# A change to a kernel

A Trainium2 kernel in raw Bass. Each change is traced through the code before it is run; then its result is given, and at the end why.

## The inputs

From the reference program:

~~~python
D_MODEL = 1024
BATCH = 1
SEQ = 256
DEPTH = 2
NSA_HEADS = 8
NSA_GROUPS = 2
NSA_HPG = NSA_HEADS // NSA_GROUPS
NSA_DK = 64
NSA_DV = 64
CMP_BLOCK = 32
CMP_STRIDE = 16
SLC_BLOCK = 64
N_SELECT = 16
WINDOW = 512
MLA_HEADS = 8
MLA_NOPE = 64
MLA_ROPE = 32
MLA_V = 64
MLA_Q_RANK = 384
MLA_KV_RANK = 256
ROPE_THETA = 10000.0
D_FF = 2816
N_MOD = 9
Q_BLOCK = 128
NORM_EPS = 1e-6
IN_SPLITS = (
    NSA_HEADS * NSA_DK,
    NSA_GROUPS * NSA_DK,
    NSA_GROUPS * NSA_DV,
    NSA_GROUPS * NSA_DK,
    NSA_GROUPS * NSA_DV,
    NSA_GROUPS * NSA_DK,
    NSA_GROUPS * NSA_DV,
    3 * NSA_HEADS,
    MLA_Q_RANK,
    MLA_KV_RANK,
    MLA_ROPE,
    2 * D_MODEL,
)
IN_TOTAL = sum(IN_SPLITS)
N_MIXERS = 2
N_A_LAYERS = (DEPTH + 1) // 2
N_B_LAYERS = DEPTH // 2
RMS_EPS = 1e-6
LRU_WIDTH = D_MODEL
LRU_HEADS = 4
LRU_BLOCK = LRU_WIDTH // LRU_HEADS
CONV_WIDTH = 4
LRU_C = 8.0
RWKV_HEAD = 64
RWKV_HEADS = D_MODEL // RWKV_HEAD
DECAY_LORA = 64
AAA_LORA = 64
GATE_LORA = 128
def setup_inputs(seed=0):
    out = dict(first_inputs(seed))
    for name, value in second_inputs(seed + 1).items():
        if name != "x":
            out[name + "_2"] = value
    return out
def setup_inputs(seed=0):
    import zlib
    import numpy as np
    out = dict(_drawn_inputs(seed))
    spreads = {}
    factors = {'cmpk_pe': 3.374,
     'mla_q_norm': 8.0,
     'mla_kv_norm': 5.332,
     'a_conv_b_2': 2.81,
     'a_gate_b_2': 8.0,
     'b_w1_2': 8.0,
     'b_w2_2': 8.0,
     'b_a0_2': 2.907,
     'b_a1_2': 2.999,
     'b_a2_2': 3.08,
     'b_gn_b_2': 33.685,
     'a_b_in_2': 3.126,
     'b_gn_g_2': 2.667}
    for name, (base, spread) in spreads.items():
        noise = np.random.default_rng([zlib.crc32(name.encode()), seed]).standard_normal(out[name].shape)
        drawn = base * np.exp(spread * noise) if base else spread * noise
        out[name] = __import__('jax').numpy.asarray(drawn.astype(out[name].dtype))
    for name, factor in factors.items():
        out[name] = (out[name] * factor).astype(out[name].dtype)
    return out
~~~

## The kernel

This version passes the check below. Parts that the changes do not touch are left out, as marked.

~~~python
import numpy as np
import concourse.bass as bass
from concourse import mybir
from contextlib import ExitStack
F32 = mybir.dt.float32
F32R = mybir.dt.float32r
ALU = mybir.AluOpType
ACT = mybir.ActivationFunctionType
AX = mybir.AxisListType
P = 128
D = 1024
S = 256
KD = D // P
QT = S // P
DEPTH = 2
# ... lines 16 to 19 left out
GROUPS = 2
HPG = HEADS // GROUPS
# ... lines 22 to 26 left out
QH = NOPE + ROPE
# ... lines 28 to 45 left out
HEAP = 112 * 256
TILES = 8
CW = TILES * P
# ... lines 49 to 65 left out
    turn = np.zeros((P, S))
# ... lines 67 to 110 left out
class Halves:
# ... lines 112 to 114 left out
        return self.both[:, i]
# ... lines 116 to 122 stand in the diff
          "kk_a": "kk", "key_copied": "key_tok", "key_swapped": "key_tok", "exp_before": "exp_plus", "inv_t_copied": "y_inv"}
# ... lines 124 to 127 left out
def t_bank(n, q):
# ... lines 129 to 134 stand in the diff
    def __init__(self, nc, ctx, seen):
# ... lines 136 to 143 left out
    def did(self, name, key, also=(), by=1):
        kind = "bank_filled" if name.endswith("_raw") else SHARED.get(name, name)
        self.counts[kind] = self.counts.get(kind, 0) + by
        for event in ((name, key), *also):
            assert event not in self.events, event
            self.events[event] = (kind, self.counts[kind], self.taken)
        return self.sem(kind), by
    def of(self, name, key):
        if self.seen is None:
            return self.sem("first_writing"), 1
        sem, count, taken = self.seen[(name, key)]
        if (name, key) in self.events:
            taken = self.events[(name, key)][2]
        if not self.fixed:
            self.taken = max(self.taken, taken)
        return self.sem(sem), count
def program(nc, dram, out, seen, stream):
    ctx = ExitStack()
    with ctx:
        led = Ledger(nc, ctx, seen)
        did, of = led.did, led.of
        order = []
        kinds, split_no = [], {}
        def ahead(taken):
            free, taken = taken % 1 > 0, int(taken)
# ... lines 169 to 177 left out
        def sb(name, shape, dtype=F32):
# ... lines 179 to 190 left out
        consts = sb("consts", [P, CONST_W])
# ... lines 192 to 197 stand in the diff
        nmax = sb("nmax", [P, 4, HPG])
# ... lines 199 to 205 left out
        heap = sb("heap", [P, HEAP])
        free = [0]
        def take(n):
            free[0] += n
            assert free[0] <= HEAP, free
            return heap[:, free[0] - n:free[0]]
# ... lines 212 to 226 left out
        latent_cols = take((KQ + KKV) * S)
        latent_n = latent_cols.rearrange("p (k t) -> p k t", t=S)
        cmp_prob_t = latent_cols[:, 0:GROUPS * HPG * P].rearrange("p (g j k q) -> p g j k q", g=GROUPS, j=HPG, k=1)
# ... lines 230 to 235 stand in the diff
        key_tok = take(QT * 2 * ROPE).rearrange("p (t c) -> p t c", t=QT)
        kcc = take(CMP_STRIDE)
# ... lines 238 to 243 stand in the diff
        gu = scores[:, :, :, :].rearrange("p a (b m) t -> p (a b) m t", m=2)
# ... lines 245 to 252 left out
        free[0] = 0
        slot = [tall() for _ in range(HEAP // (KD * S))]
        def slots(a, n, off=0):
            return heap[:, a * KD * S + off:a * KD * S + off + n]
        mem_n = slot[0]
        t_out, t_sq = slot[11], slot[12]
        UW = S + CONV - 1
        y_br = slot[1]
        u_pad = slots(2, KD * UW).rearrange("p (k t) -> p k t", t=UW)
        conv, rg, ig, decay, th, lru_b, lru_h = slot[4:11]
        conv_hl = halves("conv", 9 * KD * S)
# ... lines 264 to 270 stand in the diff
        up2 = slots(9, KD * S).rearrange("p (a m t) -> p a m t", m=2, t=S)
        def by_head(i, n=1):
            return slots(i, n * KD * S).rearrange("p (q h m t) -> p q h m t", q=QT, h=RH, m=n)
# ... lines 274 to 299 left out
        SUM_A, SUM_B, SUM_C, PART, SUM_X, ROOT, RSTD, RSTD_X, RX2, RX4 = range(10)
# ... lines 301 to 325 left out
        def vec(name, i=0, n=1):
            a = VEC_AT[name][0]
            return vecs[:, a + i:a + i + n]
# ... lines 329 to 335 left out
        def cols(b, w=S, at=0):
            return bank[:, b, at:at + w]
        ident, ones, eps = const("ident"), const("ones"), const("eps")
        UNITS, PV = [], []
# ... lines 340 to 368 left out
        ADA_FIRST = [seg * KD + k for k in range(KD) for seg in (1, 0)]
        slot_of = {}
        held = {}
        block = ctx.enter_context(nc.Block())
# ... lines 373 to 380 stand in the diff
                sp.dma_start(ring[:, n % RING, 0:w], dram[name][i][:, 0:w]).then_inc(
                    led.sem(f"weights_in_{n % RING}"), 16)
            for j in range(KD // 2):
                sp.wait_ge(*of("x_added", ((DEPTH - 1, 5), 2 * j + 1)))
                sp.dma_start(out[:, 2 * j:2 * j + 2, :], X[:, 2 * j:2 * j + 2, :]).then_inc(
                    *did("out_stored", j, by=16))
            sp.wait_ge(*of("out_stored", KD // 2 - 1))
        @block.tensor
        def _(pe):
            led.taken, led.fixed = 0, True
            readers = {}
            def refill(*banks):
                for b in banks:
                    for event in readers.pop(b, ()):
                        pe.wait_ge(*of(*event))
# ... lines 396 to 415 left out
            def arrived(name, i, w=CW):
                n = take_chunk(name, i, w, "whole")
                pe.wait_ge(led.sem(f"weights_in_{n % RING}"), 16 * (n // RING + 1))
                return ring[:, n % RING, 0:w], ("weights_used", n)
            def mm(o, w, r, first, last):
                return nc.tensor.matmul(o, w, r, start=first, stop=last)
            def hold(b, n):
                refill(b)
                for _ in range(n):
                    mm(cols(b, P), ident, ident, True, True)
            turn = [0]
            def next_bank(n=4):
                turn[0] += 1
                b = (turn[0] - 1) % n
                refill(b)
                return b
            def ada_take(chunks):
                for i in chunks:
                    slot_of[i] = take_chunk("w_ada", i, CW, "ada")
# ... lines 435 to 439 left out
            def squares_sum(n, k, kn, tts=range(QT)):
                if k == 0:
                    refill(4, 5)
                pe.wait_ge(*of("squares", (n, k)))
                src = sq if isinstance(n, int) else t_sq
                for t in tts:
                    mn = mm(bank[:, 4 + t, 0:1], src[:, k, t * P:(t + 1) * P], ones[:, 0:1],
                            k == 0, k == kn - 1)
# ... lines 448 to 472 stand in the diff
                        f = (KD - 1) * part
                        if n in JOINED:
                            hold(7, 2)
                        if part:
                            pe.wait_ge(*of(SUM_DONE[what], (n, f)))
                        else:
                            pe.wait_ge(*of("sum_added", (n, what, KD - 2)))
# ... lines 480 to 482 left out
                mn.then_inc(*did("square_sums", n))
                readers[4] = readers[5] = [("mix_sums", n)]
            def spread_two(n, n2):
                for m, which, b in ((n, RSTD, 6), (n2, RSTD_X, 7)):
# ... lines 487 to 492 stand in the diff
                        pe.wait_ge(*of("rroot", m))
                        for t in range(QT):
                            mn = mm(cols(b, P, t * P), mix_stat[:, which, t:t + 1].broadcast_to((P, P)), ident,
                                    True, True)
                        all_used()
                        mn.then_inc(*did("rstd", m))
                        readers[b] = [("rstd_read", m)]
# ... lines 500 to 505 stand in the diff
                w, *used = cut(name, i)
                b = next_bank() if b is None else b
                for k in range(KD):
                    mn = mm3(cols(b), w, k, [part[:, k, :] for part in x], k == 0, k == KD - 1)
                mn.then_inc(*did(*done, also=used))
                readers[b] = readers_of
                held[done] = b
            def project_wide(name, i, x, done, readers_of, b):
# ... lines 514 to 517 left out
                mn.then_inc(*did(*done, also=used))
                readers[b] = readers_of
            def project_wide_first(items, x, ready, after=()):
# ... lines 521 to 526 stand in the diff
                    for w, *used, done, readers_of, b in took:
                        mn = mm_wide(b, w, k, x, k, k == 0, k == KD - 1)
                        if k == KD - 1:
                            mn.then_inc(*did(*done, also=used))
# ... lines 531 to 546 left out
            def down(name, i0, x, kt, hidden, s, norm, reader="residual", ffn=None):
# ... lines 548 to 550 left out
                for f in range(KD):
                    ada_step(ffn, KF + f)
                    b = next_bank()
                    for k in range(kt):
# ... lines 555 to 569 left out
                        elif ends:
                            mn.then_inc(*did("chunk_used", (s, m), also=ends))
                    readers[b] = [(reader, (s, f))]
                    held["down_raw", (s, f)] = b
                if isinstance(norm, int) and norm < 6:
                    squares_of_two(norm)
                else:
                    if norm == (1, 1):
                        mem_key(1, KD - 2, 7, 0, 4)
                    mix_sums(norm, 0 if norm == (1, 1) else 6)
            def ffn(s, l, which, norm, next_norm):
                spread(norm)
                def items(f):
                    return [(which + "_gate", l * KF + f, ("gate_raw", (s, f)), [("gate_up", (s, f))],
                             pair_bank(2 * f)),
# ... lines 585 to 591 stand in the diff
                    ada_step(s, 0)
# ... lines 593 to 601 left out
            def mix(l, s, norm, next_norm):
# ... lines 603 to 841 left out
                for c in range(4):
                    for name, x, first in (("w_a", oa_hl, 0), ("w_b", ob_hl, 2)):
# ... lines 844 to 848 left out
                        for e in range(2):
# ... lines 850 to 854 left out
                            mn.then_inc(*did(name + "_raw", (l, f), also=used if e else []))
# ... lines 856 to 876 stand in the diff
                            f = 2 * h + e
                            if f % 4 == 0:
                                w, *used = cut("a_gate_w", (g * KD + f) // 4)
# ... lines 880 to 896 left out
            def mem_key(i, f, b, k0, k1):
# ... lines 898 to 900 left out
                w, used = key_chunk[0]
                for k in range(k0, k1):
                    if (i, f) == (0, 0):
                        pe.wait_ge(*of("normed2", ("mem", k)))
                    mn = mm(cols(b), w[:, k * P:(k + 1) * P], mem_n[:, k, :], k == 0, k == KD - 1)
                if k1 == KD:
# ... lines 907 to 928 stand in the diff
# ... lines 929 to 931 left out
                for q in range(QT):
                    refill(4 + 2 * q, 5 + 2 * q)
                    for h in range(MH):
                        for k in range(2):
                            pe.wait_ge(*of("mem_q", (i, 2 * h + k)))
                            mn = mm(bank[:, 4 + 2 * q + h // 2, (h % 2) * S:(h % 2 + 1) * S],
                                    q2[:, 2 * h + k, q * P:(q + 1) * P], k2[:, 2 * h + k, :],
# ... lines 939 to 945 stand in the diff
                    for h in range(MH):
                        for k in range(QT):
                            c = (h % 2) * S + k * P
                            mn = nc.tensor.transpose(bank[:, 4 + 2 * q + h // 2, c:c + P],
                                                     sc2[:, q, h, k * P:(k + 1) * P], ident)
# ... lines 951 to 958 stand in the diff
                    pe.wait_ge(*of("mem_prob_t_b", (i, q)))
# ... lines 960 to 966 stand in the diff
                hold(7, 9)
# ... lines 968 to 1277 left out
        def _(dve):
# ... lines 1279 to 1281 left out
            def work_ahead(upto):
                led.fixed = True
                for n in range(worked[0], upto):
                    worked[0] = n + 1
                    if kinds[n] == "cut":
                        j = split_no[n]
                        dve.wait_ge(*of("weight_upper", j))
                        V.tensor_tensor(w_lo[:, n % RING, :], ring[:, n % RING, :],
                                        w_hi[:, j % SPLITS, :].bitcast(F32), ALU.subtract).then_inc(
                            *did("weight_lower", j))
                    elif kinds[n] == "ada":
                        i = order[n][1]
                        half = 0.5 if i // KD % NMOD in (2, 8) else 1.0
                        if n == 0:
                            dve.wait_ge(*of("c_act", 0))
                            dve.wait_ge(*of("bias_half", 0))
                        dve.wait_ge(led.sem(f"weights_in_{n % RING}"), 16 * (n // RING + 1))
                        w = ring[:, n % RING, :]
                        V.tensor_tensor_reduce(w, w, c_rows[:, :], half, vec("b_ada", i), ALU.mult, ALU.add,
                                               mod[:, i:i + 1]).then_inc(
                            *did("ada_mod", i, also=[("weights_used", n)]))
                led.fixed = False
            def due(name, key):
                event = of(name, key)
                if not starting[0]:
                    work_ahead(ahead(int(led.taken)))
                return event
            def modulated(*chunks):
                for i in chunks:
                    work_ahead(slot_of[i] + 1)
                    dve.wait_ge(*of("ada_mod", i))
# ... lines 1313 to 1323 left out
            def rstd(n, w=QT):
                dve.wait_ge(*due("root", n))
                V.reciprocal(root[:, 2, 0:w], root[:, 1, 0:w]).then_inc(*did("rroot", n))
# ... lines 1327 to 1484 left out
            def step(ins, also=()):
                link[0] += 1
                ins.then_inc(*did("dve_chain", link[0], also=also))
                dve.wait_ge(*due("dve_chain", link[0]))
# ... lines 1489 to 1495 stand in the diff
            V.tensor_scalar(lam[:, 0, :], lam[:, 0, :], 0.0, None, ALU.max)
            V.tensor_tensor(lam[:, 3, :], vec("final_norm", 0, KD), vec("ln", 0, KD), ALU.mult).then_inc(
# ... lines 1498 to 1516 left out
                    V.scalar_tensor_tensor(mem_n[:, k, :], mem_n[:, k, :], vec("mem_norm", k), cols(4), ALU.mult,
                                           ALU.mult).then_inc(
                        *did("normed2", ("mem", k), also=[("rstd_read", "mem")] if k == KD - 1 else []))
# ... lines 1520 to 1617 left out
            def recurrent(i):
# ... lines 1619 to 1628 left out
                for k in range(KD):
# ... lines 1630 to 1635 left out
                    for tap in range(1, CONV):
                        step(V.scalar_tensor_tensor(conv[:, k, :], u_pad[:, k, tap:tap + S],
                                                    vec("conv_w", tap * KD + k), conv[:, k, :],
                                                    ALU.mult, ALU.add),
# ... lines 1640 to 1647 stand in the diff
                    V.tensor_tensor(ig[:, k, :], ig[:, k, :], conv[:, k, :], ALU.mult).then_inc(
                        *did("i_conv", k))
                for k in range(KD):
                    dve.wait_ge(*due("lru_tanh", k))
# ... lines 1652 to 1821 left out
                    V.tensor_tensor(of_heads(lak, n), ps[:, 1, 0], mask("before"), ALU.mult).then_inc(
                        *did("mats_part", (n, 0)))
# ... lines 1824 to 1916 left out
        def _(act):
# ... lines 1918 to 1920 left out
            def work_ahead(upto):
                led.fixed = True
                for n in range(worked[0], upto):
                    worked[0] = n + 1
                    if kinds[n] == "cut":
                        j = split_no[n]
                        act.wait_ge(led.sem(f"weights_in_{n % RING}"), 16 * (n // RING + 1))
                        if j >= SPLITS:
                            act.wait_ge(*of("cut_used", j - SPLITS))
                        A.activation(w_hi[:, j % SPLITS, :], ring[:, n % RING, :], ACT.Copy).then_inc(
                            *did("weight_upper", j))
                led.fixed = False
            def due(name, key):
                event = of(name, key)
                if not starting[0]:
                    work_ahead(ahead(led.taken))
                return event
# ... lines 1938 to 1945 left out
            def squares(n, ready):
# ... lines 1947 to 1952 left out
            def root_of(n, counts=(D,)):
                act.wait_ge(*due("square_sums", n))
                for c, cnt in enumerate(counts):
                    A.activation(root[:, 1, 2 * c:2 * c + 2], bank[:, 4:6, c], ACT.Sqrt, scale=1.0 / cnt, bias=eps
                                 ).then_inc(*did("root_part", (n, c), also=[("root", n)] * (c == len(counts) - 1)))
            def mix_root(n, what, ready):
# ... lines 1959 to 1966 stand in the diff
                    A.activation(xn[:, k, :], xn[:, k, :], ACT.Identity, bias=sh(k)).then_inc(
# ... lines 1968 to 1974 stand in the diff
                            act.wait_ge(*due("hidden_lower", (s, f - 4)))
                        b = pair_bank(2 * f)
                        A.activation(gu[:, f % 4], bank[:, b:b + 2, S:2 * S], ACT.Copy).then_inc(
                            *did("gate_up_half", (s, f)))
                    if s == 0 and f == 8:
                        act.dma_start(attn_consts, dram["attn_consts"]).then_inc(
                            *did("attn_consts_in", 0, by=16))
                        act.dma_start(w2[:, :, :], dram["w2"]).then_inc(*did("w2_in", 0, by=16))
# ... lines 1983 to 1986 left out
                    if f >= 2:
# ... lines 1988 to 1993 stand in the diff
                    A.activation(wk[:, i, :], cols(held["in_raw", (l, i)]), ACT.Square).then_inc(*did("squares", (("m", l), i)))
                for i in range(2, 4):
                    act.wait_ge(*due("in_raw", (l, 5 + i)))
                    A.activation(kv_t[:, i, :], cols(held["in_raw", (l, 5 + i)]), ACT.Copy).then_inc(*did("kv_attn", (l, i)))
# ... lines 1998 to 2092 left out
                for part in range(1, len(GATE_PARTS)):
# ... lines 2094 to 2110 stand in the diff
                    shift(n, lambda k: mods(l, 3 * s3, k))
# ... lines 2112 to 2140 left out
            def recurrent(i):
                for f in LRU_ORDER:
                    if f >= KD:
                        evac("lru_in_raw", f, u_pad[:, f - KD, CONV - 1:], "lru_in", ACT.Identity,
                             bias=vec("b_in", f))
                        k = f - KD - 1
                        if k >= 0:
                            upper(conv_hl, k, conv[:, k, :], ("conv", k), ("conv_upper", k))
# ... lines 2149 to 2155 stand in the diff
                             bias=vec("gate_b", g * KD + f))
                act.wait_ge(*due("lam", 0))
                act.wait_ge(*due("lru_gate", (0, KD - 1)))
                for k in range(KD):
                    A.activation(decay[:, k, :], rg[:, k, :], ACT.Exp, scale=lam[:, 3, k:k + 1]).then_inc(
                        *did("lru_decay", k))
                    A.activation(th[:, k, :], rg[:, k, :], ACT.Tanh, scale=lam[:, 2, k:k + 1]).then_inc(
                        *did("lru_tanh", k))
                keys(i, range(2))
                for k in range(KD):
                    act.wait_ge(*due("lru_mult_sq", k))
                    A.activation(lru_b[:, k, :], lru_b[:, k, :], ACT.Sqrt).then_inc(*did("lru_mult", k))
# ... lines 2168 to 2172 left out
                mixed((i, 0), (i, 1), ln(i, 1), lambda f: vec("b_out", f))
            def keys(i, fs=range(KD)):
# ... lines 2175 to 2180 stand in the diff
                act.wait_ge(*due("rstd_x", (i, 2)))
                for q in range(QT):
                    act.wait_ge(*due("mem_neg_max", (i, q)))
                    for h in range(MH):
                        A.activation(sc2[:, q, h, :],
# ... lines 2186 to 2196 stand in the diff
                                 bank[:, 4 + 2 * q, :].rearrange("p (j k q) -> p j k q", j=2, k=2),
                                 ACT.Copy).then_inc(*did("mem_prob_t_a", (i, q)))
                for q in range(QT):
                    act.wait_ge(*due("mem_out_raw", (i, q)))
                    A.activation(o2_hl[0][:, :, q * P:(q + 1) * P],
                                 bank[:, 2 * q:2 * q + 2, :].rearrange("p b (f q) -> p (b f) q", f=4),
                                 ACT.Copy).then_inc(*did("mem_out_upper", (i, q)))
# ... lines 2204 to 2220 left out
            def delta_mixer(i):
                act.dma_start(delta_consts[:, :], dram["delta_consts"]).then_inc(
                    *did("delta_consts_in", 0, by=16))
                def part(j, k):
                    A.activation(xs_t[j][:, k, :], xn[:, k, :], ACT.Identity,
                                 scale=vecs[:, mu_rest + {3: 1, 4: 4, 5: 5}[j] * KD + k:][:, 0:1]).then_inc(
# ... lines 2227 to 2291 left out
            def delta_core():
# ... lines 2293 to 2311 left out
                for q in range(QT):
                    act.wait_ge(*due("pu_raw", q))
                    A.activation(head_units(q, 0), solved_banks(q, 0), ACT.Copy).then_inc(*did("pu_front", q))
                for cs, bs in (((0, 1), (0, 1)), ((2, 3), (6, 7))):
                    act.wait_ge(*due("own_raw", cs))
                    for c, b in zip(cs, bs):
                        A.activation(xn[:, :, c * CH:(c + 1) * CH],
# ... lines 2319 to 2325 stand in the diff
                due("rstd", n)
            def entered_upper(n, n2, gain):
                for k in range(KD):
# ... lines 2329 to 2331 left out
                    A.activation(xn_hl[0][:, k, :], X[:, k, :], ACT.Identity, scale=gain(k)).then_inc(
                        *did("normed_upper", (n2, k)))
                due("rstd", n)
# ... lines 2335 to 2343 stand in the diff
# ... lines 2344 to 2354 left out
        def _(pool):
# ... lines 2356 to 2363 left out
            def sums(n):
                for f in range(1, KD - 1):
                    for what in sums_of(n):
                        pool.wait_ge(*of(SUM_DONE[what], (n, f)))
                        if f > 1:
                            pool.wait_ge(*of("sum_added", (n, what, f - 1)))
                        acc = sum_tile(n, what, 0)
                        G.tensor_tensor(acc, acc, sum_tile(n, what, f), ALU.add).then_inc(
                            *did("sum_added", (n, what, f)))
            def added(n):
                for k in range(n[1] != 5, KD):
# ... lines 2375 to 2380 stand in the diff
# ... lines 2381 to 2383 left out
                G.tensor_tensor(rope_k[rr, :], rope_k[rr, :], const("turn")[rr, :], ALU.mult).then_inc(
# ... lines 2385 to 2390 left out
                    G.tensor_tensor(x, x, bcast_mid(const("turn")[rr, :], 2), ALU.mult).then_inc(
                        *did("turned", (l, p2)))
# ... lines 2393 to 2399 left out
# ... lines 2400 to 2406 stand in the diff
# ... lines 2407 to 2409 left out
                    for k in range(KD):
                        pool.wait_ge(*of("rkv", (1, k)))
                        G.tensor_tensor(kk_t[:, k, :], k_t[:, k, :], vec("k_k", k).broadcast_to((P, S)), ALU.mult).then_inc(
# ... lines 2413 to 2453 left out
def tiles(w):
    k, f = w.shape
    t = w.reshape(k // P, P, f // P, P).transpose(2, 0, 1, 3)
    return np.ascontiguousarray(t.reshape(-1, TILES, P, P).transpose(0, 2, 1, 3)).reshape(-1, P, CW)
def columns(v):
    return v.reshape(-1, P).T
def laid_out(x):
    a = {k: np.asarray(v) for k, v in x.items()}
    L = range(DEPTH)
# ... lines 2463 to 2481 left out
    each = lambda f: np.concatenate([f(l) for l in L])
# ... lines 2483 to 2516 left out
# ... lines 2517 to 2524 stand in the diff
    for target in (*scrap, nc):
        dram = {k: target.dram_tensor(k + "_dram", s, F32, kind="ExternalInput").ap()
# ... lines 2527 to 2539 left out
~~~

## The check

Each version is built for the chip and then run in the instruction-level simulator with its race detector on. The run must end, and the outputs must be finite and agree with the reference within bounds. A version can fail by a data race, a semaphore race, a deadlock, NaN or inf, wrong values, a read of memory that it has not written, or a refusal by the build. The simulator fills memory that was never written with NaN and refuses most reads of bytes that still belong to an earlier tile.

## Change 1, to the kernel above

~~~diff
--- before.py
+++ after.py
@@ -116,7 +116,8 @@
     def __iter__(self):
         return iter((self.both[:, 0], self.both[:, 1]))
 FILLED = ("square_sums", "rstd", "head_sums", "head_spread", "chunk_used")
-SHARED = {"root_part": "root", **{n: "bank_filled" for n in FILLED},
+SHARED = {"root_part": "root", "mem_root": "root", "mem_gained": "lru_tanh", "mem_rstd": "rden",
+          "mem_kept": "x_in", "mem_back": "x_in", "mem_v_in": "mem_in", **{n: "bank_filled" for n in FILLED},
           **{n: "half_copied" for n in ("gate_up_half", "up2_half", "mixed_half")},
           **{n: "halves_added" for n in ("gate_up", "up2", "mixed")},
           "xs_part": "xs_upper", "mu_rest": "gain_product", "k_gain": "lora_out", "k_mixed": "kk",
@@ -129,6 +130,11 @@
     return turn_of(n) ^ (4 if q else 2)
 def i_bank(n, q):
     return turn_of(n) ^ (4 * (n == LEVELS - 1) + 2 * q)
+VALUE_BANKS = [0, 1, 2, 3, 6, 7, 3, 6]
+EARLY_VALUES = [(0, f) for f in range(KD - 1)] + [(1, f) for f in range(KD - 1)]
+AT_START = len(VALUE_BANKS)
+def value_at(n):
+    return EARLY_VALUES[AT_START + n - 1]
 def inv_t_done(n, q):
     return ("inv_t" if q else "inv_t_copied"), (n, q)
 class Ledger:
@@ -192,6 +198,8 @@
         vecs = sb("vecs", [P, VEC_W])
         mod = sb("mod", [P, DEPTH * NMOD * KD])
         c_rows = sb("c_rows", [P, D])
+        mem_store = nc.dram_tensor("mem_store", (P, KD, S), F32, kind="Internal").ap()
+        value_store = nc.dram_tensor("value_store", (DEPTH, P, KD, QT, P), F32, kind="Internal").ap()
         silu = sb("silu", [P, 2, S])
         root = sb("root", [P, 4, 4])
         mix_stat = sb("mix_stat", [P, 10, QT])
@@ -230,6 +238,7 @@
         v_mla = tall(QT, HEADS * DK)
         oa_hl = parts("branch_a", free[0], free[0] + HPG * S, n=HPG)
         take(2 * HPG * S)
+        branch_b_at = free[0]
         ob_hl = parts("branch_b", free[0], free[0] + HPG * S, n=HPG)
         take(2 * HPG * S)
         cmp_h = take(2 * CMP_STRIDE).rearrange("p (v n) -> p v n", v=2)
@@ -238,6 +247,8 @@
         vcc = take(P)[0:CMP_STRIDE, :]
         rope_k = take(S)
         attn_consts = take(ATTN_W)
+        mem_g = heap[:, branch_b_at:branch_b_at + KD * S].rearrange("p (k t) -> p k t", t=S)
+        value_stage = take(2 * S).rearrange("p (u c) -> p u c", u=2)
         bank = ctx.enter_context(nc.psum_tensor("banks", [P, 8, 512], F32))
         hid = arena.rearrange("p (k t) -> p k t", t=S)
         hid_hl = halves("hidden", 0, KF)
@@ -264,7 +275,7 @@
         lru_hl = halves("lru", 5 * KD * S)
         q2, k2 = slot[1], slot[13]
         o2_hl = halves("memory_read", 9 * KD * S)
-        v2 = slots(5, KD * S).rearrange("p (k c) -> p k c", k=QT)
+        v2 = slots(5, KD * S).rearrange("p (f t c) -> p f t c", f=KD, t=QT)
         sc2 = slots(2, KD * S).rearrange("p (u h k) -> p u h k", u=QT, h=MH)
         pt2 = slots(3, KD * S).rearrange("p (u h k q) -> p u h k q", u=QT, h=MH, k=QT)
         hid2_hl = halves("hidden2", KD * S, KF2)
@@ -373,8 +384,8 @@
         @block.sync
         def _(sp):
             led.taken = 0
+            sp.dma_start(vecs[:, :], dram["vecs"]).then_inc(*did("vecs_in", 0, by=16))
             sp.dma_start(c_rows[:, :], dram["c_rows"]).then_inc(*did("c_in", 0, by=16))
-            sp.dma_start(vecs[:, :], dram["vecs"]).then_inc(*did("vecs_in", 0, by=16))
             for n, (name, i, w) in enumerate(stream):
                 if n >= RING:
                     sp.wait_ge(*of("weights_used", n - RING))
@@ -448,25 +459,62 @@
                 if k == kn - 1:
                     mn.then_inc(*did("square_sums", n))
                     readers[4] = readers[5] = [("root", n)]
+            value_chunk = [None]
+            def mem_value(l, f, b, a, z, late=False):
+                for m in range(a, z):
+                    t, k = m // KD, m % KD
+                    if m == 0:
+                        refill(b)
+                        value_chunk[0] = arrived("c_w_v", l * KD + f)
+                    if m < KD:
+                        if (l, f) == EARLY_VALUES[0]:
+                            pe.wait_ge(*of("mem_gained", k))
+                        elif (l, f) in (value_at(2), value_at(5)) and m == 0:
+                            pe.wait_ge(*of("mem_back", l if (l, f) == value_at(5) else 0))
+                    w, used = value_chunk[0]
+                    src = mem_n if late else mem_g
+                    mn = mm(cols(b, P, t * P), src[:, k, t * P:(t + 1) * P], w[:, k * P:(k + 1) * P],
+                            k == 0, k == KD - 1)
+                if z == QT * KD:
+                    mn.then_inc(*did("mem_v_raw", (l, f), also=[used]))
+                    readers[b] = [("mem_v", (l, f))]
+                    held["mem_v_raw", (l, f)] = b
+            def early_value(u, a=0, z=QT * KD):
+                n = u + 1 - AT_START
+                mem_value(*EARLY_VALUES[u], VALUE_BANKS[u] if n < 1 else 3 if n == 6 else 7, a, z)
+            def gap_value(n, a, z):
+                early_value(AT_START + n - 1, a, z)
             def squares_of_two(n):
-                hold(7, 0 if n == "mem" else 3)
+                gap_value(n, 0, 4)
                 pe.wait_ge(*of("sum_added", (n, SUM_A, KD - 2)))
                 squares_sum(n, 0, KD)
                 squares_sum(n, KD - 1, KD)
             def all_used():
                 led.taken = len(order) + 0.5
             def spread(n):
-                hold(7, 4)
+                if n:
+                    gap_value(n, 4, 10)
                 refill(4)
                 pe.wait_ge(*of("rroot", n))
                 for t in range(QT):
                     mn = mm(cols(4, P, t * P), root[:, 2, t:t + 1].broadcast_to((P, P)), ident, True, True)
                 mn.then_inc(*did("rstd", n))
                 readers[4] = [("rstd_read", n)]
-                if n != "mem":
-                    hold(7, 8 if n else 60)
+                if n:
+                    gap_value(n, 10, 16)
+                    hold(6, 4)
+            def spread_mem():
+                refill(4)
+                pe.wait_ge(*of("mem_rstd", 0))
+                for t in range(QT):
+                    mn = mm(cols(4, P, t * P), root[:, 3, t:t + 1].broadcast_to((P, P)), ident, True, True)
+                mn.then_inc(*did("rstd", "mem"))
+                readers[4] = [("rstd_read", "mem")]
             def mix_sums(n, wait=0):
-                hold(7, wait)
+                if n == 6:
+                    gap_value(n, 0, 5)
+                else:
+                    hold(7, wait)
                 refill(4, 5)
                 for part in range(2):
                     for what in sums_of(n):
@@ -487,6 +535,8 @@
                     if m is not None:
                         if n == (1, 1):
                             mem_key(1, KD - 2, 7, 4, 7)
+                        elif n == 6:
+                            gap_value(n, *((5, 9) if m == n else (9, 13)))
                         else:
                             hold(7 if m == n else 5, 4)
                         refill(b)
@@ -500,6 +550,10 @@
                 if n == (1, 1):
                     mem_key(1, KD - 2, 7, 7, KD)
                     mem_keys(1, [KD - 1])
+                elif n == 6:
+                    gap_value(n, 13, 16)
+                    spread_mem()
+                    hold(5, 4)
                 else:
                     hold(5, 12 if n2 == (1, 0) else 10)
             def project(name, i, x, done, readers_of, b=None):
@@ -521,6 +575,7 @@
                 for *_, b in items:
                     refill(b)
                 took = [(*cut(name, i), done, readers_of, b) for name, i, done, readers_of, b in items]
+                held.setdefault("first_cuts", len(order))
                 ada_take(after)
                 for k in range(KD):
                     pe.wait_ge(*of(ready[0], (ready[1], k)))
@@ -585,7 +640,7 @@
                             (which + "_up", l * KF + f, ("up_raw", (s, f)), [("gate_up", (s, f))],
                              pair_bank(2 * f + 1))]
                 project_wide_first(items(0) + items(1)[0:1], xn_hl, ("normed_lower", norm),
-                                   ADA_FIRST[KD + 4:] if s == 0 else ())
+                                   ADA_FIRST[KD + 2:] if s == 0 else ())
                 if s == 0:
                     hold(7, 8)
                 else:
@@ -856,21 +911,41 @@
                             readers[b] = [(name + "_gated", (l, f))]
                             held[name + "_raw", (l, f)] = b
                 down("w_out", l * KD, xn_hl, KD, "merged_lower", s, next_norm)
+            early_value(0)
+            ada_take(ADA_FIRST[0:2])
+            early_value(1)
+            ada_take(ADA_FIRST[2:4])
             pe.wait_ge(*of("consts_in", 0))
             for k in range(KD):
                 squares_sum(0, k, KD)
-            ada_take(ADA_FIRST[:KD + 4])
+            early_value(2)
+            ada_take(ADA_FIRST[4:6])
+            early_value(3)
+            ada_take(ADA_FIRST[6:7])
+            refill(5)
+            pe.wait_ge(*of("sum_added", ("mem", SUM_A, KD - 2)))
+            pe.wait_ge(*of("squares", ("mem", KD - 1)))
+            for t in range(QT):
+                for k in (0, KD - 1):
+                    mn = mm(bank[:, 5, t:t + 1], t_sq[:, k, t * P:(t + 1) * P], ones[:, 0:1], k == 0, k == KD - 1)
+            mn.then_inc(*did("square_sums", "mem"))
+            readers[5] = [("root", "mem")]
+            early_value(4)
+            ada_take(ADA_FIRST[7:9])
+            early_value(5)
+            ada_take(ADA_FIRST[9:10])
+            early_value(6)
+            early_value(7)
             for l in range(DEPTH):
                 ffn(3 * l, l, "ffn1", 3 * l, 3 * l + 1)
                 mix(l, 3 * l + 1, 3 * l + 1, 3 * l + 2)
                 ffn(3 * l + 2, l, "ffn2", 3 * l + 2, 3 * l + 3)
             spread_two(6, (0, 0))
             def recurrent(i):
+                turn[0] = 0
                 project_all([("a_w_in", f, ("lru_in_raw", f), [("lru_in", f)])
                              for f in LRU_ORDER],
                             xn_hl, ("normed_lower", (i, 0)))
-                squares_of_two("mem")
-                spread("mem")
                 for g in range(2):
                     for h in range(LRU_HEADS):
                         for e in range(2):
@@ -907,22 +982,6 @@
                     mn.then_inc(*did("mem_k_raw", (i, f), also=[used]))
                     readers[b] = [("mem_k", (i, f))]
                     held["mem_k_raw", (i, f)] = b
-            def mem_values(i):
-                for e in range(2):
-                    bs = [2 * e, 2 * e + 1]
-                    refill(*bs)
-                    for k in range(KD):
-                        if k % 2 == 0:
-                            w, used = arrived("c_w_v", (i * 2 + e) * KD // 2 + k // 2)
-                        for t in range(QT):
-                            mn = mm(cols(bs[t], 512), mem_n[:, k, t * P:(t + 1) * P],
-                                    w[:, k % 2 * 512:(k % 2 + 1) * 512], k == 0, k == KD - 1)
-                        if k == KD - 1:
-                            mn.then_inc(*did("mem_v_raw", (i, e), also=[used]))
-                        elif k % 2:
-                            mn.then_inc(*did("chunk_used", (i, "v", e, k), also=[used]))
-                    readers[bs[0]] = readers[bs[1]] = [("mem_v", (i, e))]
-                    held["mem_v_raw", (i, e)] = bs[0]
             def cross(i):
                 project_all([("c_w_q", i * KD + f, ("mem_q_raw", (i, f)), [("mem_q", (i, f))])
                              for f in range(KD)], xn_hl, ("normed_lower", (i, 2)))
@@ -939,7 +998,7 @@
                                     k == 0, k == 1)
                     mn.then_inc(*did("mem_scores_raw", (i, q)))
                     readers[4 + 2 * q] = readers[5 + 2 * q] = [("mem_exps", (i, q))]
-                mem_values(i)
+                mem_value(i, KD - 1, next_bank(), 0, QT * KD, late=True)
                 for q in range(QT):
                     refill(4 + 2 * q, 5 + 2 * q)
                     pe.wait_ge(*of("mem_probs", (i, q)))
@@ -951,8 +1010,8 @@
                     mn.then_inc(*did("mem_prob_t_raw", (i, q)))
                     readers[4 + 2 * q] = [("mem_prob_t_a", (i, q))]
                     readers[5 + 2 * q] = [("mem_prob_t_b", (i, q))]
-                for e in range(2):
-                    pe.wait_ge(*of("mem_v", (i, e)))
+                pe.wait_ge(*of("mem_v", (i, KD - 1)))
+                pe.wait_ge(*of("mem_v_in", i))
                 for q in range(QT):
                     refill(2 * q, 2 * q + 1)
                     pe.wait_ge(*of("mem_prob_t_a", (i, q)))
@@ -960,7 +1019,7 @@
                     for f in range(KD):
                         for k in range(QT):
                             mn = mm(bank[:, 2 * q + f // 4, (f % 4) * P:(f % 4 + 1) * P],
-                                    v2[:, k, f * P:(f + 1) * P], pt2[:, q, f // 2, k, :],
+                                    v2[:, f, k, :], pt2[:, q, f // 2, k, :],
                                     k == 0, k == QT - 1)
                     mn.then_inc(*did("mem_out_raw", (i, q)))
                     readers[2 * q] = readers[2 * q + 1] = [("mem_out_lower", (i, q))]
@@ -1489,7 +1548,9 @@
             bias_steps()
             modulated(KD, 0, KD + 1, 1, KD + 2, 2)
             rstd(0)
-            modulated(KD + 3, 3)
+            modulated(KD + 3)
+            dve.wait_ge(*due("root", "mem"))
+            V.reciprocal(root[:, 3, 0:QT], root[:, 0, 0:QT]).then_inc(*did("mem_rstd", 0))
             lv = vec("lam", 0, KD)
             step(V.tensor_scalar(lam[:, 0, :], lv, -1.0, None, ALU.mult))
             step(V.tensor_tensor(lam[:, 1, :], lv, lam[:, 0, :], ALU.max), [("lam_abs", 0)])
@@ -1640,8 +1701,8 @@
                              [("conv", k)] if tap == CONV - 1 else [])
                     for done in [k - 1] * (k > 0) + [k] * (k == KD - 1):
                         lower(conv_hl, done, conv[:, done, :], ("conv_upper", done), ("conv_lower", done))
-                rstd("mem")
                 dve.wait_ge(*due("rstd", "mem"))
+                dve.wait_ge(*due("mem_in", 1))
                 mem_normed()
                 for k in range(KD):
                     dve.wait_ge(*due("lru_gate", (1, k)))
@@ -1959,8 +2020,36 @@
                 act.wait_ge(*due(ready, n))
                 A.activation(stat_of(ROOT), stat_of(what), ACT.Sqrt, scale=1.0 / D, bias=eps).then_inc(
                     *did("root_part", (n, 0), also=[("root", n)]))
+            def value_out(u):
+                l, f = EARLY_VALUES[u]
+                if u == 0:
+                    act.wait_ge(*due("mem_rstd", 0))
+                act.wait_ge(*due("mem_v_raw", (l, f)))
+                if u >= 2:
+                    act.wait_ge(*due(f"value_stored_{u % 2}", u - 2))
+                b = held["mem_v_raw", (l, f)]
+                for t in range(QT):
+                    ins = A.activation(value_stage[:, u % 2, t * P:(t + 1) * P], cols(b, P, t * P), ACT.Identity,
+                                       scale=root[:, 3, t:t + 1])
+                ins.then_inc(*did("mem_v", (l, f)))
+                act.wait_ge(*due("mem_v", (l, f)))
+                act.dma_start(value_store[l][:, f], value_stage[:, u % 2, :].rearrange("p (t c) -> p t c", t=QT)
+                              ).then_inc(*did(f"value_stored_{u % 2}", u, by=16))
+            def values_in(i):
+                us = [u for u, (l, f) in enumerate(EARLY_VALUES) if l == i]
+                for u in us[-2:]:
+                    act.wait_ge(*due(f"value_stored_{u % 2}", u))
+                act.dma_start(v2[:, 0:KD - 1], value_store[i][:, 0:KD - 1]).then_inc(*did("mem_v_in", i, by=16))
             def shift(n, sh):
                 for k in range(KD):
+                    if n == 0 and k in (1, 4):
+                        value_out({1: 2, 4: 3}[k])
+                    if n == 0 and k == 5:
+                        value_out(4)
+                        work_ahead(held["first_cuts"])
+                        value_out(5)
+                    if n == 0 and k == 7:
+                        value_out(6)
                     if k == KD - 2:
                         starting[0] = False
                     act.wait_ge(*due("scaled", (n, k)))
@@ -1968,7 +2057,11 @@
                         *did("normed", (n, k)))
                     upper(xn_hl, k, xn[:, k, :], ("normed", (n, k)), ("normed_upper", (n, k)))
             def ffn(s):
+                value_out(AT_START + s - 1)
                 for f in range(KF + 2):
+                    if s == 0 and f == 4:
+                        act.wait_ge(*due("mem_gained", KD - 1))
+                        act.dma_start(mem_store, mem_g).then_inc(*did("mem_kept", 0, by=16))
                     if f < KF:
                         act.wait_ge(*due("up_raw", (s, f)))
                         if f >= 4:
@@ -1988,6 +2081,9 @@
                         upper(hid_hl, f - 2, gu[:, (f - 2) % 4, 0, :], ("hidden", (s, f - 2)),
                               ("hidden_upper", (s, f - 2)))
             def mix(l, s):
+                value_out(AT_START + s - 1)
+                if l == 0:
+                    act.wait_ge(*due("mem_kept", 0))
                 for i in range(KQ + KKV):
                     act.wait_ge(*due("in_raw", (l, i)))
                     A.activation(latent[:, i, :], cols(held["in_raw", (l, i)]), ACT.Copy).then_inc(*did("latent", (l, i)))
@@ -2094,17 +2190,32 @@
                     merge_gate(part)
                 for f in range(KD):
                     upper(xn_hl, f, xn[:, f, :], ("merged", (s, f)), ("merged_upper", (s, f)))
+                act.dma_start(mem_g, mem_store).then_inc(*did("mem_back", l, by=16))
+            act.dma_start(mem_n, dram["mem"]).then_inc(*did("mem_in", 0, by=16))
             act.dma_start(X[:, :, :], dram["x"]).then_inc(*did("x_in", 0, by=16))
             act.dma_start(consts[:, :], dram["consts"]).then_inc(*did("consts_in", 0, by=16))
+            act.wait_ge(*due("vecs_in", 0))
+            act.wait_ge(*due("mem_in", 0))
+            for k in range(KD):
+                A.activation(mem_g[:, k, :], mem_n[:, k, :], ACT.Identity, scale=vec("mem_norm", k)).then_inc(
+                    *did("mem_gained", k))
             act.wait_ge(*due("c_in", 0))
             A.activation(c_rows[:, :], c_rows[:, :], ACT.Silu).then_inc(*did("c_act", 0))
+            for k in range(KD):
+                A.activation(t_sq[:, k, :], mem_n[:, k, :], ACT.Square).then_inc(*did("squares", ("mem", k)))
             act.wait_ge(*due("x_in", 0))
             squares(0, None)
+            act.wait_ge(*due("consts_in", 0))
             root_of(0)
+            act.wait_ge(*due("square_sums", "mem"))
+            A.activation(root[:, 0, 0:QT], bank[:, 5, 0:QT], ACT.Sqrt, scale=1.0 / D, bias=eps).then_inc(
+                *did("mem_root", 0, also=[("root", "mem")]))
             act.wait_ge(*due("lam_abs", 0))
             A.activation(lam[:, 2, :], lam[:, 1, :], ACT.Exp, scale=-1.0).then_inc(*did("lam_exp", 0))
             act.wait_ge(*due("lam_exp", 0))
             A.activation(lam[:, 2, :], lam[:, 2, :], ACT.Ln, bias=1.0).then_inc(*did("lam_ln", 0))
+            value_out(0)
+            value_out(1)
             for l in range(DEPTH):
                 for s3 in range(3):
                     n = 3 * l + s3
@@ -2149,7 +2260,6 @@
                     else:
                         evac("lru_in_raw", f, y_br[:, f, :], "lru_in", ACT.Gelu_apprx_tanh, bias=vec("b_in", f))
                 upper(conv_hl, KD - 1, conv[:, KD - 1, :], ("conv", KD - 1), ("conv_upper", KD - 1))
-                root_of("mem")
                 for g, dst in ((0, rg), (1, ig)):
                     for f in range(KD):
                         evac("lru_gate_raw", (g, f), dst[:, f, :], "lru_gate", ACT.Sigmoid,
@@ -2175,6 +2285,7 @@
                 for f in fs:
                     evac("mem_k_raw", (i, f), k2[:, f, :], "mem_k")
             def cross(i):
+                values_in(i)
                 for f in range(KD):
                     evac("mem_q_raw", (i, f), q2[:, f, :], "mem_q", scale=256 ** -0.5)
                 mix_root((i, 2), SUM_X, "mix_sums")
@@ -2186,11 +2297,9 @@
                                      bank[:, 4 + 2 * q + h // 2, (h % 2) * S:(h % 2 + 1) * S], ACT.Exp,
                                      scale=mix_stat[:, RSTD_X, q:q + 1], bias=nmax[:, q, h:h + 1], accum_out=den[:, q, h:h + 1]).then_inc(
                             *did("mem_exp", (i, q, h), also=[("mem_exps", (i, q))] if h == MH - 1 else []))
-                for e in range(2):
-                    act.wait_ge(*due("mem_v_raw", (i, e)))
-                    b = held["mem_v_raw", (i, e)]
-                    A.activation(v2[:, :, e * 512:(e + 1) * 512], bank[:, b:b + 2, :], ACT.Copy).then_inc(
-                        *did("mem_v", (i, e)))
+                act.wait_ge(*due("mem_v_raw", (i, KD - 1)))
+                A.activation(v2[:, KD - 1].rearrange("p t c -> p (t c)"), cols(held["mem_v_raw", (i, KD - 1)]),
+                             ACT.Copy).then_inc(*did("mem_v", (i, KD - 1)))
                 for q in range(QT):
                     act.wait_ge(*due("mem_prob_t_raw", (i, q)))
                     A.activation(pt2[:, q, 0:2, :, :],
@@ -2319,7 +2428,7 @@
                                      bank[:, b, :].rearrange("p (k t) -> p k t", t=CH), ACT.Copy).then_inc(
                             *did("own", c))
             two_roots(6, (0, 0))
-            act.dma_start(mem_n, dram["mem"]).then_inc(*did("mem_in", 0, by=16))
+            act.dma_start(mem_n, dram["mem"]).then_inc(*did("mem_in", 1, by=16))
             def normed_upper(n):
                 for k in range(KD):
                     upper(xn_hl, k, xn[:, k, :], ("normed2", (n, k)), ("normed_upper", (n, k)))
@@ -2335,9 +2444,7 @@
                 for k in range(KD):
                     A.activation(t_sq[:, k, :], X[:, k, :], ACT.Square).then_inc(*did("squares", (n2, k)))
             normed_upper((0, 0))
-            act.wait_ge(*due("mem_in", 0))
-            for k in range(KD):
-                A.activation(t_sq[:, k, :], mem_n[:, k, :], ACT.Square).then_inc(*did("squares", ("mem", k)))
+            value_out(AT_START + 5)
             for i in range(DEPTH):
                 if i == 0:
                     recurrent(i)
@@ -2375,6 +2482,7 @@
                     pool.wait_ge(*of("mixed_n", (n, k)))
                     G.tensor_tensor(X[:, k, :], X[:, k, :], t_out[:, k, :], ALU.add).then_inc(
                         *did("x_added", (n, k)))
+            sums("mem")
             for l in range(DEPTH):
                 ffn(3 * l)
                 sums(3 * l + 1)
@@ -2400,7 +2508,6 @@
                 sums(3 * l + 2)
                 ffn(3 * l + 2)
                 sums(3 * l + 3)
-            sums("mem")
             for i in range(DEPTH):
                 if i == 1:
                     for k in range(KD):
@@ -2517,8 +2624,7 @@
     for n in ("c_w_q", "c_w_o", "m_w_up", "m_w_down"):
         d[n] = each(lambda l: tiles(a[n + "_2"][l]))
     d["c_w_kv"] = each(lambda l: tiles(a["c_w_kv_2"][l][:, 0:D]))
-    d["c_w_v"] = a["c_w_kv_2"][:, :, D:].reshape(DEPTH, KD // 2, 2, P, 2, 512).transpose(
-        0, 4, 1, 3, 2, 5).reshape(-1, P, CW)
+    d["c_w_v"] = each(lambda l: tiles(a["c_w_kv_2"][l][:, D:]))
     return {k: np.ascontiguousarray(v) for k, v in d.items()}
 def build(scrap, nc, shapes):
     seen, stream = None, []
~~~

### Trace

1. The hunks in order.
 - `SHARED` puts six mem events on old semaphores. `VALUE_BANKS`, `EARLY_VALUES` (14 pairs) and `AT_START = 8` are new.
 - DRAM gains `mem_store` and `value_store`.
 - `mem_g` aliases the branch_b region (2048 floats). `value_stage` takes 512 more floats of `heap`. `v2` becomes `p f t c`.
 - SP swaps its `vecs` and `c_rows` loads.
 - PE gains `mem_value`, `early_value`, `gap_value` and `spread_mem`, and mem sums in bank 5. `mem_values` is dropped, and `ada_take` is split.
 - DVE writes `root[:, 3]` from `root[:, 0]`.
 - ACT gains `value_out`, `values_in`, the `mem_kept` and `mem_back` DMAs, an early `mem_in` 0 and a later `mem_in` 1.
 - Pool moves `sums("mem")` forward. The host relays `c_w_v` through `tiles`.

2. Are the shared semaphores mixed between engines, or met by the wrong increment? `x_in` counts x 16, `mem_kept` 32, `mem_back` 48 and 64, all from ACT's queue. ACT waits for x before `squares(0, None)` and for `mem_kept` at the top of `mix` l=0. `mem_back` 1 follows `value_out` of u=11, whose PE work follows u=9, which waited for 48. `mem_in` counts 16, 32, then `mem_v_in` 48 and 64. DVE waits for 32 ahead of the LRU work that ACT waits for before `cross(0)`. `mem_root` and `mem_gained` are ACT increments, like `root_part` and `lru_tanh`. The printed increments are ordered; the line that increments `rden` is left out.

3. Do the value indices line up? The start makes u=0..7. Gap n makes u = 7+n: n=1 gives 8, n=2 gives 9, n=6 gives 13. `value_out(AT_START + s - 1)` takes u=7 in ffn s=0, 8 in mix s=1, 9 in s=2, up to 12 in s=5. `value_out(AT_START + 5)` takes 13. A gap runs 0..4, 4..10, 10..16, or for n=6 0..5, 5..9, 9..13, 13..16, so all 16 matmuls are issued once. Each of the two accumulations starts at k=0 and ends at k=7.

4. Can the interleaved gaps spoil a PSUM group? Gap banks are 7, or 3 for n=6. At n=6 `spread_two` uses 6 and 7 and its holds use 5; `mix_sums` uses 4 and 5. None of these is bank 3. The Trainium skill's PSUM page says `first_mm` clears bits over a bank's written quadrants. In a value bank the t=1 group opens only after t=0 ends, so the cleared bits concern finished columns. These groups hold.

5. Are the new operands legal? `value_out` reads PSUM on ACT with a `[P,1]` scale and writes SBUF. DMAs move only SBUF and DRAM. PE reads SBUF `mem_g` and a ring chunk. Per chunk, `tiles` gives eight k tiles of one f, matching `w[:, k * P:(k + 1) * P]`. `v2[:, f, k, :]` matches the new view. All fit.

6. Who writes `mem_g` before its reads? ACT writes it under `mem_gained` k, and u=0 waits for every k. It is stored by `mem_kept`, and ACT waits for that before attention's work in `mix`. u=8 is read by ACT at the top of `mix` s=1, so PE has finished with the old bytes. u=9 waits for `mem_back` 0 and u=12 for `mem_back` 1. `mem_store` is read only after `mem_kept`. The start of the branch_b region is set by left-out takes, so its overlap with `t_sq` cannot be placed.

7. Are the DRAM values complete when loaded? `values_in(0)` has u=0..6 and waits for u=5 on `value_stored_1` (48) and u=6 on `value_stored_0` (64). Each store waits for the store two earlier, so all seven are complete. `values_in(1)` waits for u=12 and 13. `v2`'s last column group comes from the late value. DRAM order is closed.

8. What guards `value_stage` itself? Every wait on `value_stored_*` is a new name, so an unchanged left-out line cannot contain one. The waits are `act.wait_ge(*due(f"value_stored_{u % 2}", u - 2))` in `value_out`, and `us[-2:]` in `values_in`. First trip with a guard: u=2 waits for u=0 and then overwrites half 0. Middle: u=8 waits for u=6. Last: u=13 waits for u=11, writes half 1, waits for its own `mem_v`, and issues the store. After that no `value_out` remains. The stores of u=12 (half 0, count 112) and u=13 (half 1, count 112) are next waited for in `values_in(1)`, in `cross(1)`. `values_in(0)` asks only for 64 and 48.

9. Is the memory of `value_stage` reused before `cross(1)`? It comes from `take(2 * S)`, so it is within `heap`. Then `free[0] = 0` and `slot = [tall() for _ in range(HEAP // (KD * S))]` cut the same heap anew: 28672 / 2048 = 14 slots, with none left over. It therefore lies under some slot of the second half. Its exact column depends on left-out takes, but it follows all attention tiles, which points to the high slots: `t_out` 11, `t_sq` 12, `k2` 13.

10. If it is under `k2`: `recurrent(0)` runs `keys(i, range(2))`, which evacuates into `k2[:, f, :]`, and all eight f are filled before the layer 0 scores. The evacuation waits for `mem_k_raw` from PE, which depends on mem normalisation and weight chunks, not on a value store. If it is under slot 12: ACT squares into `t_sq` in layer 0. Under 11: `t_out` carries the layer's residual output. Lower slots hold `y_br`, `u_pad`, `conv` and the gates, all written in `recurrent(0)`. Each writer precedes `cross(1)`.

11. Does ACT's queue order close it? The DMA is issued by ACT, but its read is done by SDMA engines. The Trainium skill's DMA page says the ordering available is the completion semaphore; the issuing engine going on does not show the read done. In time the store probably ends long before `k2` is written, but for u=13 no wait says so. PE's `mem_v_in` 0 wait covers a different DMA and cannot stand for the earlier one, since the same page gives no completion order between DMAs.

12. Space: 512 floats are added under `assert free[0] <= HEAP`; `ATTN_W` and earlier takes are left out, so the total cannot be formed. `root[:, 0]` and `root[:, 3]` are written by no other printed line.

13. Weighing. Indices, banks, `mem_g` and the DRAM copies close on the printed waits. The remaining fault is the last two staging stores: the SBUF source of u=13's is rewritten by layer 0 of the second half with no wait for its completion. It exists on every schedule as an unordered pair, wherever the stage lies in the slots that are rewritten. The values would probably still be right. The forecast is that the race detector reports a DMA read of `value_stage` against a later write of the reused heap.

Verdict before the run: it fails with a data race (chance of passing: 36 in 100).

### Result

The version failed with a data race.

~~~text
RaceCondition: Single-core race (core 0)
READ(c_rows) without proper synchronization with prior op WRITE(c_rows) which is Activation instruction #12, but this READ is only synchronized with Activation instructions through #0.
Prior Instruction I-21966 : ACT Activation wait:S[c_in]>=16 out=[dt.float32@c_rows_set:[[1024, 128], [1, 1024]]] in=[dt.float32@c_rows_set:[[1024, 128], [1, 1024]], 0, 1, 0] func=ActivationFunctionType.Silu  update:S[c_act]++1
Current Instruction I-17867 : DVE TENSOR_TENSOR_REDUCE wait:S[weights_in_1]>=16 out=[dt.float32@weight_ring_set+1024:[[8192, 128], [1, 1024]], dt.float32@mod_set+8:[[144, 128], [1, 1]]] in=[dt.float32@weight_ring_set+1024:[[8192, 128], [1, 1024]], dt.float32@c_rows_set:[[1024, 128], [1, 1024]], dt.float32@vecs_set+8:[[586, 128], [1, 1]], 1] isa_opcode=174 verify=True op_name=TENSOR_TENSOR_REDUCE rd1_en=True subdim=0 shape=CustomDveShape.TTSS imm2=0.0 row=1 perf_max=0 stateful=False 
~~~

## Trying a fix

The message says DVE reads `c_rows` with no wait that covers ACT's Silu (#12, which increments `c_act`); the read is synchronized with Activation only through #0. DVE's own printed wait is `weights_in_1` >= 16. Its operands, ring offset 1024 and `mod` column 8, give n=1 and i=8, which is `ADA_FIRST[0]`. In DVE's `work_ahead` the waits for `c_act` and `bias_half` stand under `if n == 0`, inside the branch for kind "ada". The change put `early_value(0)` before the first `ada_take`, so stream entry 0 is a `c_w_v` chunk and the first ada chunk is entry 1; both waits vanish. A repair must put them before the first ada reduction wherever it stands in the stream. Testing the chunk's index does this and keeps the new order. No other printed `work_ahead` branch singles out entry 0.

~~~diff
--- before.py
+++ after.py
@@ -1352,5 +1352,5 @@
                         i = order[n][1]
                         half = 0.5 if i // KD % NMOD in (2, 8) else 1.0
-                        if n == 0:
+                        if i == ADA_FIRST[0]:
                             dve.wait_ge(*of("c_act", 0))
                             dve.wait_ge(*of("bias_half", 0))
~~~

`ADA_FIRST[0]` is 8, taken once and before every other ada chunk, so both waits return ahead of all reads of `c_rows`, and no count or space changes. `c_act` needs only the early loads and ACT's `mem_gained` work, so no cycle shows. The main risk is a hidden second fault: the last two reads of `value_stage`, trace step 13, may race with second-half writes; left-out takes decide where that tile lies. Chance of passing: 57 in 100.

The patched version deadlocked.

~~~text
DeadlockException: Deadlock detected!
simulate(): machine quiescent with 19 timeline(s) still parked — deadlock:
  core 0 I-103: parked on SemWait { wait: SyncWait { sync_type: semaphore, id: 111, ant_name: Some("ada_mod"), wait_mode: sem_ge_imm, wait_value: Some(8), wait_reg: None }, receive_overhead_ns: 0 }
  core 0 I-1776: parked on SemWait { wait: SyncWait { sync_type: semaphore, id: 119, ant_name: Some("mem_v"), wait_mode: sem_ge_imm, wait_value: Some(4), wait_reg: None }, receive_overhead_ns: 12 }
  core 0 I-17901: parked on SemWait { wait: SyncWait { sync_type: semaphore, id: 110, ant_name: Some("bank_filled"), wait_mode: sem_ge_imm, wait_value: Some(11), wait_reg: None }, receive_overhead_ns: 11 }
[cut]
~~~

### A second try, on top of the first

The first fault is gone and another that it hid now shows. PE likely waits for `mem_v` 4, the evacuation of u=3: `early_value(6)` refills bank 3. ACT does `value_out(3)` in `shift` at k=4, after `scaled` (0, 3), which likely needs `rstd` 0. Counting PE's fills, `bank_filled` 11 is that `rstd`, issued by `spread(0)` after u=6 and u=7: a cycle. SP's `ada_mod` 8 follows. Both values must come after `spread(0)`. A second cycle likely lies behind: cuts at 18, 19 and 20, six ada chunks to 26, and entry 26 needs slot 18, freed only after `normed_lower` 7, which needs entry 26. Two ada chunks move ahead of the cuts. Step 13's staging stores get their waits too.

~~~diff
--- before.py
+++ after.py
@@ -504,4 +504,7 @@
                     gap_value(n, 10, 16)
                     hold(6, 4)
+                else:
+                    early_value(6)
+                    early_value(7)
             def spread_mem():
                 refill(4)
@@ -641,5 +644,5 @@
                              pair_bank(2 * f + 1))]
                 project_wide_first(items(0) + items(1)[0:1], xn_hl, ("normed_lower", norm),
-                                   ADA_FIRST[KD + 2:] if s == 0 else ())
+                                   ADA_FIRST[KD + 4:] if s == 0 else ())
                 if s == 0:
                     hold(7, 8)
@@ -934,7 +937,5 @@
             ada_take(ADA_FIRST[7:9])
             early_value(5)
-            ada_take(ADA_FIRST[9:10])
-            early_value(6)
-            early_value(7)
+            ada_take(ADA_FIRST[9:12])
             for l in range(DEPTH):
                 ffn(3 * l, l, "ffn1", 3 * l, 3 * l + 1)
@@ -2446,4 +2447,6 @@
             normed_upper((0, 0))
             value_out(AT_START + 5)
+            for u in (AT_START + 4, AT_START + 5):
+                act.wait_ge(*due(f"value_stored_{u % 2}", u))
             for i in range(DEPTH):
                 if i == 0:
~~~

PE issues `rstd` 0 first, ACT then frees bank 3 at k=4 and bank 6 at k=5, and u=6 and u=7 follow. The values become entries 18 and 19, the cuts 20 to 22, the last ada chunk 26, which needs only u=6's slot. The staging stores end before layer 0 starts. Left-out lines of `cut`, DVE's scaling loop and `pair_bank` may hold another cycle, and later aliases of the heap stay unproven. Chance of passing: 52 in 100.

The patched version passed the check.

The pass confirms a buildable order without race or deadlock; it was not run on a chip. It cures both faults, but u=6 and u=7 are now issued after `rstd` 0 instead of before `spread(0)`. The second cycle was inferred, since the lines of `cut` and of the scaling loop are left out, and no run tested the ada move or the stage waits alone. "The staging stores end before layer 0 starts" is too strong: only ACT is held. The layer 1 waits in `values_in` are now redundant.

## Why change 1 failed

The rule is that a wait orders an engine only if it is issued; it comes from the code and the message. Before the change `ada_take` was the first take in the printed start, so index 0 was an ada chunk and both waits stood. The Trainium skill says that engines run in parallel and synchronize only through semaphores, so a chip could multiply by `c_rows` before Silu: harm, not run.

The second fault has another rule: an in-order engine must not wait for a bank whose reader needs something that the same engine issues later. Bank 3 holds u=3 and is wanted again by u=6. Its reader stands inside `shift`, behind scaled columns of norm 0, while PE had the refill ahead of `spread(0)`. The printed PE lines make `rstd` 0 the eleventh count of `bank_filled`, which the deadlock message shows as awaited; the loop that makes `scaled` is left out. In the kernel before the change the start made no value matmuls, so no refill for a value stood there.

The trace in hindsight. The verdict of a data race was right, but the cause and the forecast report were wrong. Step 1 noted "`ada_take` is split", and no step numbered the chunks against `if n == 0:`.

Step 13 is false in "Indices, banks, `mem_g` and the DRAM copies close on the printed waits": no step set the refill of bank 3 against `value_out(3)` in `shift`, and the first try's run deadlocked. It is also false in "The remaining fault is the last two staging stores" and in forecasting a report on `value_stage`.

Step 8's count of the waits holds, but steps 9 to 11 rested on a left-out column for the stage. Step 11 is also too broad in "cannot stand for the earlier one": within one queue of one DMA engine, a later packet's write comes after an earlier packet's read. The `mem_v_in` 0 load is issued on ACT's queue after both stores, so where the stores use the same engines, its full count also shows that their reads of the stage are done. It does not cover writes of the heap that come before that wait, such as those in `recurrent(0)`. The missing waits for u=12 and 13 before `cross(1)` are real in the code, yet no run reports them. The patched version adds them after `value_out(AT_START + 5)`, so its pass does not settle whether the failing version's overlap was a race.

To carry over. When a change puts other chunks ahead in a numbered stream, recheck each one-time wait tied to a fixed index, such as 0: it may sit in a branch that this index no longer enters. Then check that no bank refill placed ahead of a step waits for a reader that needs that step.
